# A change to a kernel

A Trainium2 kernel in raw Bass. Each change is traced through the code before it is run; then its result is given, and at the end why.

## The inputs

From the reference program:

~~~python
D_MODEL = 2048
BATCH = 1
SEQ = 512
DEPTH = 1
DEC_BATCH = 8
DEC_SEQ = 8
PAST_LEN = 512
PAGE_SIZE = 128
H_RET = 8
DK_RET = 128
DV_RET = 256
RET_CHUNK = 128
H_SB = 8
D_SB = 128
SB_BLOCK = 128
SB_BIAS_INIT = -8.0
ROPE_BASE = 10000.0
EPS_RMS = 1e-6
EPS_GN = 1e-5
W_RET_QK = H_RET * DK_RET
W_RET_V = H_RET * DV_RET
W_SB = H_SB * D_SB
SPLITS = (W_RET_QK, W_RET_QK, W_RET_V, W_RET_V, W_SB, W_SB, W_SB, W_SB, D_MODEL, D_MODEL)
IN_COLS = 2 * W_RET_QK + 2 * W_RET_V + 4 * W_SB + 2 * D_MODEL
kernel_name = 'retention_stickbreaking_gated_hybrid_step'
_drawn_inputs = setup_inputs
def setup_inputs(seed: int = 0) -> dict:
    key = jax.random.key(seed)
    ks = jax.random.split(key, 14)
    n_pages = PAST_LEN // PAGE_SIZE
    n_used = DEC_BATCH * n_pages
    n_pool = n_used + n_used // 4
    f32 = jnp.float32
    x_prompt = jax.random.normal(ks[0], (BATCH, SEQ, D_MODEL), f32)
    x_sample = jax.random.normal(ks[1], (DEC_BATCH, DEC_SEQ, D_MODEL), f32)
    state_ret = 0.5 * jax.random.normal(ks[2], (DEPTH, DEC_BATCH, H_RET, DK_RET, DV_RET), f32)
    cache_sb_k = jax.random.normal(ks[3], (DEPTH, n_pool, PAGE_SIZE, H_SB, D_SB), f32)
    cache_sb_v = jax.random.normal(ks[4], (DEPTH, n_pool, PAGE_SIZE, H_SB, D_SB), f32)
    page_table = jax.random.permutation(ks[5], n_pool)[:n_used].reshape(DEC_BATCH, n_pages).astype(jnp.int32)
    norm_gain = 1.0 + 0.01 * jax.random.normal(ks[6], (DEPTH, D_MODEL), f32)
    w_in = jax.random.normal(ks[7], (DEPTH, D_MODEL, IN_COLS), f32) * D_MODEL ** -0.5
    sb_bias = SB_BIAS_INIT + 0.1 * jax.random.normal(ks[13], (DEPTH, H_SB), f32)
    ret_gn_gain = 1.0 + 0.01 * jax.random.normal(ks[8], (DEPTH, W_RET_V), f32)
    w_ret_proj = jax.random.normal(ks[9], (DEPTH, W_RET_V, D_MODEL), f32) * W_RET_V ** -0.5
    w_sb_proj = jax.random.normal(ks[10], (DEPTH, W_SB, D_MODEL), f32) * W_SB ** -0.5
    w_out = jax.random.normal(ks[11], (DEPTH, D_MODEL, D_MODEL), f32) * D_MODEL ** -0.5
    final_norm_gain = 1.0 + 0.01 * jax.random.normal(ks[12], (D_MODEL,), f32)
    return {'x_prompt': x_prompt, 'x_sample': x_sample, 'state_ret': state_ret,
            'cache_sb_k': cache_sb_k, 'cache_sb_v': cache_sb_v, 'page_table': page_table,
            'norm_gain': norm_gain, 'w_in': w_in, 'sb_bias': sb_bias, 'ret_gn_gain': ret_gn_gain,
            'w_ret_proj': w_ret_proj, 'w_sb_proj': w_sb_proj, 'w_out': w_out,
            'final_norm_gain': final_norm_gain}
def setup_inputs(seed=0):
    import zlib
    import numpy as np
    out = dict(_drawn_inputs(seed))
    spreads = {}
    factors = {'cache_sb_k': 8.0,
     'cache_sb_v': 8.0,
     'norm_gain': 3.785,
     'sb_bias': 8.0,
     'ret_gn_gain': 8.0,
     'w_sb_proj': 8.0,
     'final_norm_gain': 5.807}
    for name, (base, spread) in spreads.items():
        noise = np.random.default_rng([zlib.crc32(name.encode()), seed]).standard_normal(out[name].shape)
        drawn = base * np.exp(spread * noise) if base else spread * noise
        out[name] = __import__('jax').numpy.asarray(drawn.astype(out[name].dtype))
    for name, factor in factors.items():
        out[name] = (out[name] * factor).astype(out[name].dtype)
    return out
~~~

## The kernel

This version passes the check below. Parts that the changes do not touch are left out, as marked.

~~~python
from contextlib import ExitStack
import numpy as np
import concourse.bass as bass
from concourse import mybir
F32 = mybir.dt.float32
F32R = mybir.dt.float32r
I32 = mybir.dt.int32
ALU = mybir.AluOpType
ACT = mybir.ActivationFunctionType
P = 128
D_MODEL = 2048
SEQ = 512
NB, TS = 8, 8
NS = NB * TS
T = SEQ + NS
# ... lines 16 to 25 left out
EPS_RMS, EPS_GN = 1e-6, 1e-5
# ... lines 27 to 35 left out
_PAIR = dict(a11_in=16, a21_in=16, a22_in=16, a12_in=16, sum_made=4, hi_made=7, lo_made=7, prod=7, comb=7, p1_copied=1)
# ... lines 37 to 40 left out
PER_SB = {k: 2 * v for k, v in _PAIR.items()} | dict(
    z_act0=6, z_act1=1, z_act2=1, z_act3=5, z_dve1=5, z_dve2=5, z_dve3=4, z_read0=6, z_read1=6, z_read2=6, z_read3=9,
    qs=1, zq_ready=2, o_ev=1, lh_done=4, ll_done=3, w_ln=4, l_raw=3, l_ready=3, x_raw=3, x_ready=3, a_ready=4,
    kn=2, vn=2, s_masked=2, ls_low=1, k_out=32, v_out=32, br=1, b_out=16, gate_raw=1, ln_made=1, sig_made=1,
    **{f"k_in{b}": 64 for b in range(8)}, **{f"v_in{b}": 64 for b in range(8)})
PER_PSB = per(4, act0=2, act1=2, m_ready=4, m_out0=32, m_out1=32)
PER_RET = {k: 3 * v for k, v in _PAIR.items()} | dict(
    z_act0=1, z_dve0=5, z_dve1=3, z_act1=2, z_dve2=3, z_act2=1, z_dve3=3, z_read0=6, z_read1=5, z_read2=4, z_read3=3, stat=3,
    on=6, kd=1, qd=1, p_ready=1, km=1, s_ready=1, st_in0=64, st_in1=64, st_new=4, st_out0=64, st_out1=64, r_ready=1, r_out=16,
    rvn=2, rot=1, tab_in=16, tab_used=1, gain_in=16, gain_used=1, s_out=16, gate_raw=1, ln_made=1, sig_made=1, ks_made=1, swapped=2)
# ... lines 51 to 70 left out
    def past(self, name, k):
        v = self.value(name) + k
        if not (isinstance(v, int) and v <= 0):
            self.eng.wait_ge(self.sems[name], v)
# ... lines 75 to 81 left out
        _, _, each, before = self.loop
# ... lines 83 to 87 left out
def build(nc, x_prompt, x_sample, state_ret, cache_k, cache_v, page_table, norm_gain, w_in, sb_bias, gn_gain,
# ... lines 89 to 91 left out
    with ctx:
# ... lines 93 to 96 left out
        S = {n: ctx.enter_context(nc.semaphore(n)) for n in names}
# ... lines 98 to 105 left out
        XH, _ = sb("XH", [P, KT, T], F32R)
        XL, _ = sb("XL", [P, KT, T], F32R)
        t_at = top[0]
        TH, tl_at = sb("TH", [P, 3, 8, HALF], F32R)
        TL, _ = sb("TL", [P, 3, 8, HALF], F32R)
        raw_at = top[0]
        RAW, _ = sb("RAW", [P, 5, 8, P])
        HI, _ = sb("HI", [P, 3, 8, P], F32R)
        LO, _ = sb("LO", [P, 3, 8, P], F32R)
        IDENT, _ = sb("IDENT", [P, P])
        SBB, _ = sb("SBB", [P, H])
        BIAS, _ = sb("BIAS", [P, 1])
        PT, _ = sb("PT", [1, NB * PAGES], I32)
        SSQ, _ = sb("SSQ", [P, 8])
        RSTD, _ = sb("RSTD", [P, 8])
        ws = top[0]
        XN, _ = sb("XN", [P, 5, D_MODEL], at=t_at)
        JUNK, _ = sb("JUNK", [P, D_MODEL], at=raw_at + 2 * 4096)
        QK_, at = sb("QK_", [P, 2, T], at=ws)
        VG, at = sb("VG", [P, 2, T], at=at)
        KN, _ = sb("KN", [P, 5, P], at=at)
        GS_T, _ = sb("GS_T", [P, 2, T], at=at)
        LH, at = sb("LH", [P, ZS0], F32R, at=at)
        NGB, _ = sb("NGB", [P, D_MODEL], at=at)
        RLR, _ = sb("RLR", [P, 8, T], at=at)
        RLB, _ = sb("RLB", [P, 8, T], F32R, at=at)
        KV, at = sb("KV", [P, NB, 4 * P], at=at)
        UO, _ = sb("UO", [P, 2, P], at=at)
        OV, _ = sb("OV", [P, 2, P], at=at)
        ZQ, at = sb("ZQ", [P, 4 * P], at=at)
        RHB, _ = sb("RHB", [P, 8, T], F32R, at=at)
        T1R, _ = sb("T1R", [P, 8, HALF], at=at)
        NGR, _ = sb("NGR", [1, D_MODEL], at=at)
        ZZ, at = sb("ZZ", [P, ZW + 24], at=at)
        LO_, _ = sb("LO_", [P, ZS0], F32R, at=at)
# ... lines 141 to 149 left out
        TLR, _ = sb("TLR", [P, 3, 8, HALF], at=tl_at)
# ... lines 151 to 155 left out
        RTT, _ = sb("RTT", [P, 2, T], at=at)
# ... lines 157 to 162 left out
        RVT, _ = sb("RVT", [P, 2, T], at=at)
# ... lines 164 to 168 left out
        KD, _ = sb("KD", [P, 4, P], at=at)
        VREP, _ = sb("VREP", [P, 2, 2, 4, 4, TS], at=at)
        VHI, _ = sb("VHI", [P, 2, DV], F32R, at=at + 2048)
        VALL, _ = sb("VALL", [P, 2, DV], at=at + 4096)
# ... lines 173 to 175 left out
        KREP, _ = sb("KREP", [P, 2, 4, 4, TS], at=at)
# ... lines 177 to 202 left out
        GT, _ = sb("GT", [P, 2, T], at=t_at + 50688)
# ... lines 204 to 227 left out
        def _(sp):
# ... lines 229 to 344 left out
            gates_out(d_gs, 0, QK_, 0)
# ... lines 346 to 360 left out
            for k in range(2, 4):
                weights(w_sb[0], k * P, 0)
                if k == 3:
                    gates_out(d_gs, 4, QK_, 0)
# ... lines 365 to 550 left out
        def _(pe):
# ... lines 552 to 623 left out
            def product(n, oper=OPER, hook=None):
                xh, xl = oper[n]
                to, w = BANK[INTO[n]], SLOT[n]
                if n == 0:
                    t.past("comb", -2)
                if n == 2:
                    t.past("comb", -1)
                if n == 3:
                    t.past("comb", 0)
                if n == 4:
                    t.past("p1_copied", 1)
                if n == 5:
                    t.past("comb", 2)
                if n == 6:
                    t.past("comb", 4)
# ... lines 639 to 651 left out
            def pair(after, oper=OPER, hook=None):
# ... lines 653 to 657 left out
                t.skip("comb", 7)
# ... lines 659 to 690 left out
            def sb_attention(q):
                if q == 0:
                    pe.wait_ge(S["h0_ev"], 2)
                    for g, blocks in enumerate(((0,), (1,), (2, 3))):
                        t.room(f"z_read{g}")
                        for j in blocks:
                            o, n = BLK[j]
                            c = o - SEG[g][0]
                            mm = pe.matmul(Z[g][:, c:c + n], QK_[:, 1, j * P:(j + 1) * P], QK_[:, 0, j * P:SEQ],
# ... lines 700 to 702 left out
                    pe.matmul(Z[3][0:NS, 0:NS], QK_[:, 1, SEQ:T], QK_[:, 0, SEQ:T], start=True, stop=True)\
# ... lines 704 to 708 left out
                if q == 1:
                    pe.wait_ge(S["h0_ev"], 4)
                    t.past("comb", 0)
# ... lines 712 to 739 left out
                if q == 9:
                    t.take("a_ready", 3)
                    t.take("vn", 2)
                    t.room("z_read2")
                    for j, (o, n) in enumerate(BLK):
                        mm = pe.matmul(Z[2][:, SEQ - n:SEQ], VN[:, j, :], ZZ[:, o:o + n], start=j == 0, stop=j == 3)
                    mm.then_inc(S["z_dve2"], 1)
                if q == 9:
                    t.take("ls_low")
                    t.skip("lh_done")
                    t.room("z_read3")
                    for m, part in ((0, 0), (1, 0), (1, 512), (0, 512)):
                        mm = pe.matmul(Z[3][:, 64 * m:320], MATSR[:, m, :], LO_[:, part + 192 * (1 - m):part + 512 - 256 * m],
                                       start=m == 0 and part == 0, stop=m == 0 and part == 512)
                    mm.then_inc(S["z_dve3"], 1)
                if q == 11:
                    t.take("a_ready")
                    t.room("z_read3")
                    for g in range(2):
                        for c in range(PAGES + 1):
                            for j in range(4):
                                b = 4 * g + j
                                if c == 0:
                                    t.take(f"v_in{b}", 64)
                                a0 = (ZS0 + c * NS if c < PAGES else ZN0) + b * TS
                                mm = pe.matmul(Z[3][32 * j:32 * j + 32, g * P:(g + 1) * P], ZZ[:, a0:a0 + 32],
                                               KV[:, b, c * P:(c + 1) * P] if c < PAGES else VN[:, 4, :],
                                               start=c == 0, stop=c == PAGES)
                    mm.then_inc(S["z_dve3"], 1)
                if q == 12:
                    t.take("o_ev")
                    t.room("z_read3")
                    for g in range(2):
                        mm = transpose(Z[3][:, g * P:(g + 1) * P], OV[:, g, :])
                    mm.then_inc(S["z_dve3"], 1)
            def new_keys():
                t.room("z_read0")
                for j in range(4):
                    mm = transpose(Z[0][:, j * P:(j + 1) * P], QK_[:, 1, j * P:(j + 1) * P])
                mm.then_inc(S["z_act0"], 1)
                t.room("z_read1")
                t.settle()
                transpose(Z[1][0:NS, 0:P], QK_[:, 1, SEQ:T]).then_inc(S["z_dve1"], 1)
            def sb_head(first, new):
                for u in range(2):
                    def after(n):
                        if first and u == 0 and n in (0, 2):
# ... lines 787 to 796 stand in the diff
            first_tile()
            for q in range(4, 16):
                quarter(XH, XL, q % 4 * 4, q % 4 == 0, q % 4 == 3, "act")
                if q == 9:
                    pe.wait_ge(S["h0_ev"], 2)
                    new_keys()
            t.reach("acc_read0")
            sb_head(True, True)
            with pe.Fori(2, H) as i:
                t.enter(i, 2, PER_SB)
                sb_head(False, True)
                t.leave(H - 2)
            sb_head(False, False)
            pair(nothing)
            t.past("comb", -2)
            slot[0] += 2
            for q in range(2):
                pe.wait_ge(S["lows_made"], 6 + 2 * q)
                quarter(RHB, RLB, 4 * q, q == 0, q == 1, "act")
            t.past("comb", 0)
            for p in range(3):
                unit(RHB, RLB, 0, "act", units=1)
            with pe.Fori(1, 4) as i:
                t.enter(i, 1, PER_PSB)
                for p in range(4):
                    unit(RHB, RLB, 0, "act", units=1)
                t.leave(3)
            def chunk_outputs(g):
                if g == 0:
                    t.take("p_ready")
                    t.take("qd")
                    t.take("s_ready")
                t.room(f"z_read{g}")
                for c in (2 * g, 2 * g + 1):
                    o = Z[g][:, (c % 2) * DV:(c % 2 + 1) * DV]
                    mm = pe.matmul(o, PR[:, c, :], RVN[:, c, :], start=True, stop=c == 0)
                    if c:
                        mm = pe.matmul(o, QD[:, c - 1, :], SP_[:, c - 1, :], start=False, stop=True)
                mm.then_inc(S[f"z_dve{g}"], 1)
            def sample_rows(g):
                t.take("st_in0", 32)
                t.take("st_in1", 32)
                if g == 0:
                    t.take("km")
                    t.room("z_read3")
                out = Z[3][:, g * DV:(g + 1) * DV]
                for m in range(2):
                    pe.matmul(out, POP[:, m, g, :, :].rearrange("p b n -> p (b n)"), VOP[:, m, :], start=m == 0, stop=False)
                for j in range(4):
                    b = 4 * g + j
                    mm = pe.matmul(out[32 * j:32 * j + 32, :], QM[:, b * TS:b * TS + 32], ST[:, j // 2, j % 2, :],
                                   start=False, stop=True)
                if g == 1:
                    mm.then_inc(S["z_dve3"], 1)
            def sample_states(g):
                t.room("z_read2")
                t.room("z_read0")
                for k in range(2):
                    for j, z in ((2 * g, 2), (2 * g + 1, 0)):
                        mm = pe.matmul(Z[z][:, k * DV:(k + 1) * DV], KOP[32 * j:32 * j + 32, k, :],
                                       VOP[32 * j:32 * j + 32, k, :], start=True, stop=True)
                        if k == 1:
                            mm.then_inc(S[f"z_dve{z}"], 1)
            def normed_back(g):
                if g == 0:
                    t.take("on", 4)
                t.room(f"z_read{g}")
                for c in range(4):
# ... lines 865 to 878 stand in the diff
                    t.settle()
                    for q in range(4):
                        mm = transpose(Z[3][:, q * P:(q + 1) * P], ON[:, 4 + q // 2, q % 2 * P:(q % 2 + 1) * P])
                    mm.then_inc(S["z_dve3"], 1)
            def values_by_token():
                t.past("comb", 0)
                for g, z in ((0, 2), (1, 1)):
                    t.room(f"z_read{z}")
                    for c in range(4):
                        mm = transpose(Z[z][:, c * P:(c + 1) * P], RVT[:, g, c * P:(c + 1) * P])
                    mm.then_inc(S[f"z_act{z}"], 1)
            def sample_values():
                t.skip("swapped")
                t.take("swapped")
                t.room("z_read0")
                for q in range(4):
                    mm = transpose(Z[0][:, q * P:(q + 1) * P],
                                   VREP[:, q % 2, q // 2, :, :, :].rearrange("p b c n -> p (b c n)"))
                mm.then_inc(S["z_act0"], 1)
            def query_key():
                t.take("rot")
                t.room("z_read0")
                for c in range(4):
                    mm = pe.matmul(Z[0][:, c * P:(c + 1) * P], RQK[:, 1, c * P:(c + 1) * P],
                                   RQK[:, 0, c * P:(c + 1) * P], start=True, stop=True)
                mm.then_inc(S["z_dve0"], 1)
                t.room("z_read1")
                for c in range(4):
                    mm = transpose(Z[1][:, c * P:(c + 1) * P], RQK[:, 1, c * P:(c + 1) * P])
                mm.then_inc(S["z_act1"], 1)
                t.room("z_read3")
                t.settle()
                keys = [KREP[:, g, :, :, :].rearrange("p b c n -> p (b c n)") for g in range(2)]
                queries = RQK[:, 0, SEQ:T].rearrange("p (b m n) -> p m b n", b=4, m=2)
                for g in range(2):
                    pe.matmul(Z[3][:, g * 32:(g + 1) * 32].rearrange("p (b n) -> p b n", b=4), keys[g],
                              queries[:, g, :, :], start=True, stop=True)
                for g in range(2):
                    mm = transpose(Z[3][:, (1 + g) * P:(2 + g) * P], keys[g])
                mm.then_inc(S["z_dve3"], 1)
            def chunk_states():
                t.take("kd")
                t.take("rvn", 2)
                for z, cc in ((1, (0, 1)), (2, (2, 3))):
                    t.room(f"z_read{z}")
                    for c in cc:
                        mm = pe.matmul(Z[z][:, (c % 2) * DV:(c % 2 + 1) * DV], KD[:, c, :], RVN[:, c, :],
# ... lines 926 to 956 left out
            t.past("comb", -2)
# ... lines 958 to 960 left out
            t.past("comb", 0)
# ... lines 962 to 970 left out
            def back(k, src):
                t.past("comb", 0)
# ... lines 973 to 1009 left out
            for pos, n in enumerate(LAST):
                xh, xl = OPER_M[n]
                to, w = BANK[0 if pos == 6 else INTO[n]], SLOT[pos]
                if pos == 0:
                    t.past("comb", -2)
                if pos == 2:
                    t.past("comb", -1)
                if pos == 3:
                    t.past("p1_copied", 1)
                if pos == 4:
                    t.past("comb", 2)
                if pos == 6:
                    t.past("comb", 3)
# ... lines 1023 to 1026 left out
                if pos == 5:
                    t.past("comb", 4)
# ... lines 1029 to 1035 left out
            t.past("comb", 7)
            rows_back(1)
        @block.scalar
        def _(act):
# ... lines 1040 to 1051 left out
            for n in range(6):
                if n < 5:
# ... lines 1054 to 1057 left out
                    act.activation(RSTD[0:rows, n:n + 1], SSQ[0:rows, n:n + 1], ACT.Ln, scale=1.0 / D_MODEL,
                                   bias=EPS_RMS)
                    act.drain()
                    act.activation(RSTD[0:rows, n:n + 1], RSTD[0:rows, n:n + 1], ACT.Exp, scale=-0.5)\
# ... lines 1062 to 1094 left out
            def pair(dst, ready, after, first=False, made=0):
# ... lines 1096 to 1105 left out
                t.skip("comb", 7)
            def log_one_plus(temp, x):
                t.past("comb", 0)
                act.activation(temp[:, :, :], x[:, :, :], ACT.Abs)
                act.drain()
                act.activation(temp[:, :, :], temp[:, :, :], ACT.Exp, scale=-1.0)
                act.drain()
                act.activation(temp[:, :, :], temp[:, :, :], ACT.Ln, bias=1.0).then_inc(S["ln_made"], 1)
            def sigmoid(buf):
                t.take("gate_raw")
                act.activation(buf[:, :, :], buf[:, :, :], ACT.Exp).then_inc(S["sig_made"], 1)
            def gate_parts(n, prev, temp, to):
                if n == 2:
                    log_one_plus(temp, prev)
                if n == 5:
                    sigmoid(to)
# ... lines 1122 to 1125 left out
            def softplus(lo, hi_, parts):
                act.activation(LL[:, lo:hi_], ZZ[:, lo:hi_], ACT.Abs)
                act.drain()
                act.activation(LL[:, lo:hi_], LL[:, lo:hi_], ACT.Exp, scale=-1.0)
                act.drain()
                act.activation(LL[:, lo:hi_], LL[:, lo:hi_], ACT.Ln, bias=1.0).then_inc(S["w_ln"], parts)
# ... lines 1132 to 1138 left out
            def logits_back(g):
                t.take("z_act3")
                act.activation(ZZ[:, ZS0:ZN0].rearrange("p (c b t) -> p c b t", c=PAGES, b=NB)
                               [:, :, 4 * g:4 * g + 4, :],
                               Z[3][:, :].rearrange("p (c b s) -> p c b s", c=PAGES, b=4)[:, :, :, 0:TS],
                               ACT.Identity, scale=SCALE, bias=BIAS[:, 0:1])
                act.drain().then_inc(S["z_read3"], 1)
            def weights_of(j):
                o, n = SEG[j]
                t.take("x_ready")
                act.activation(ZZ[:, o:o + n], ZZ[:, o:o + n], ACT.Exp).then_inc(S["a_ready"], 1)
            def sb_attention(n, a):
                if n == 2:
                    act.activation(BIAS[:, 0:1], SBB[:, bass.ds(a, 1)], ACT.Copy)
                    act.drain()
                    for g, (o, m) in enumerate(SEG):
                        t.take(f"z_act{g}")
                        act.activation(ZZ[:, o:o + m], Z[g][:, 0:m], ACT.Identity, scale=SCALE, bias=BIAS[:, 0:1])
                        act.drain().then_inc(S[f"z_read{g}"], 1)
                    t.take("z_act3")
                    act.activation(ZZ[0:NS, ZN0:ZW], Z[3][0:NS, 0:NS], ACT.Identity, scale=SCALE,
                                   bias=BIAS[0:NS, 0:1])
                    act.activation(QS[:, 0:NS], QK_[:, 0, SEQ:T], ACT.Copy).then_inc(S["qs"], 1)
# ... lines 1162 to 1170 left out
                        act.activation(LH[:, o:o + m], LL[:, o:o + m], ACT.Copy).then_inc(S["lh_done"], 1)
                if n == 5:
                    query_logits(0)
                    t.past("comb", 0)
                    t.room("b_out", 16)
                    act.activation(GG[:, :], VG[:, 1, :], ACT.Abs)
                    act.drain()
                    act.activation(GG[:, :], GG[:, :], ACT.Exp, scale=-1.0)
                    act.drain()
                    act.activation(GG[:, :], GG[:, :], ACT.Ln, bias=1.0).then_inc(S["ln_made"], 1)
                if n == 6:
                    even_keys(4)
                    logits_back(0)
                if n == 7:
                    even_keys(6)
                    weights_of(0)
                if n == 8:
                    query_logits(1)
                    weights_of(1)
                    t.take("gate_raw")
                    act.activation(GG[:, :], GG[:, :], ACT.Exp).then_inc(S["sig_made"], 1)
                if n == 9:
                    logits_back(1)
                    act.drain()
                    softplus(ZS0, ZW, 1)
                    weights_of(2)
                    t.take("s_masked")
                    act.activation(LO_[:, 512:1024], LL[:, 0:512], ACT.Copy).then_inc(S["lh_done"], 1)
                if n == 11:
                    t.take("s_masked")
                    act.activation(ZZ[:, ZS0:ZN0], ZZ[:, ZS0:ZN0], ACT.Exp)
                    act.activation(ZZ[0:NS, ZN0:ZW], ZZ[0:NS, ZN0:ZW], ACT.Exp).then_inc(S["a_ready"], 1)
            def new_keys():
                t.take("z_act0")
                act.activation(KN[:, 0:4, :], Z[0][:, :].rearrange("p (n d) -> p n d", n=4), ACT.Copy)\
                    .then_inc(S["kn"], 1)
                act.drain().then_inc(S["z_read0"], 1)
            def x_high(to, raw, k):
                act.wait_ge(S["t_raw"], k)
                act.activation(to, raw, ACT.Copy).then_inc(S["rh_done"], 1)
            def nothing():
                pass
            def sb_head(a, new, first=False):
                for u, dst in enumerate((QK_, VG)):
                    def after(n):
                        if first and 7 * u + n == 2:
                            act.wait_ge(S["zz_set"], 1)
# ... lines 1218 to 1225 stand in the diff
                    evacuate(0, QK_[:, 0, :])
                if q == 7:
                    x_high(TH[:, 1], TLR[:, 1], 2)
                    evacuate(1, QK_[:, 1, :])
                if q == 8:
                    x_high(TH[:, 0], TLR[:, 0], 3)
                if q == 10:
                    x_high(TH[:, 2], TLR[:, 2], 4)
                    new_keys()
                if q == 11:
                    evacuate(0, VG[:, 0, :])
                if q < 12:
                    split()
                if q == 12:
                    hi(0, True)
                if q == 14:
                    act.wait_ge(S["w_free1"], 4)
                    x_high(x_part(0, 1), T1R[:, :, :], 4)
                if q == 15:
                    evacuate(1, VG[:, 1, :])
            t.skip("h0_ev", 4)
            sb_head(0, True, True)
            with act.Fori(2, H) as i:
                t.enter(i, 2, PER_SB)
                sb_head(i - 1, True)
                t.leave(H - 2)
            sb_head(H - 1, False)
            def first_out():
                t.take("g_out0", 16)
            def branch_high(k):
                act.activation(RHB[:, k:k + 2, :], RLR[:, k:k + 2, :], ACT.Copy).then_inc(S["rh_done"], 1)
            def beside_third(n):
                gate_parts(n, VG, GS_T, VG)
                if n == 5:
                    act.wait_ge(S["rl_in"], 64)
                    act.wait_ge(S["v_out"], 32 * H)
                    branch_high(0)
                    branch_high(2)
            pair(QK_, first_out, beside_third)
            splits[0] += 2
            t.past("prod", -1)
            split()
            split()
            branch_high(4)
            branch_high(6)
            t.past("prod", 0)
            split()
            t.take("g_out1", 16)
            for k in range(16):
# ... lines 1275 to 1277 left out
                if k == 0:
                    log_one_plus(GS_T, QK_)
                if k == 1:
                    sigmoid(QK_)
# ... lines 1282 to 1288 left out
            def rstd(lo, hi_):
                t.take("stat")
                act.activation(RS5[:, lo:hi_], MV[:, lo:hi_, 1], ACT.Ln, bias=EPS_GN)
                act.drain()
                act.activation(RS5[:, lo:hi_], RS5[:, lo:hi_], ACT.Exp, scale=-0.5)
                act.activation(NM5[:, lo:hi_], MV[:, lo:hi_, 0], ACT.Copy, scale=-1.0)
                act.drain()
                for c in range(lo, hi_):
                    act.activation(NM5[:, c:c + 1], NM5[:, c:c + 1], ACT.Copy, scale=RS5[:, c:c + 1])
                act.drain()
            def apply_norm(lo, hi_, g):
                rstd(lo, hi_)
                for c in range(lo, hi_):
                    act.activation(ON[:, c, :], Z[g][:, (c - lo) * DV:(c - lo + 1) * DV], ACT.Identity,
                                   scale=RS5[:, c:c + 1], bias=NM5[:, c:c + 1]).then_inc(S["on"], 1)
# ... lines 1304 to 1313 left out
            def ret_new(n):
                if n == 9:
                    t.past("comb", 0)
# ... lines 1317 to 1320 left out
                if n == 16:
                    t.past("comb", 0)
# ... lines 1323 to 1331 left out
                if n == 17:
# ... lines 1333 to 1341 left out
                    act.activation(VALL[:, :, :], rows, ACT.Copy, scale=TAB[:, T_MV:T_MV + 1]).then_inc(S["ks_made"], 1)
                    act.drain().then_inc(S["z_read0"], 1)
                if n == 19:
                    t.take("z_act1")
                    act.activation(KD[:, :, :], Z[1][:, :].rearrange("p (n d) -> p n d", n=4), ACT.Copy,
                                   scale=TAB[:, T_KP:T_KP + 1]).then_inc(S["kd"], 1)
                    act.drain().then_inc(S["z_read1"], 1)
            def head(a):
                for u, dst in enumerate((RQK, RVT, RG)):
# ... lines 1351 to 1359 left out
                    def after(n):
                        if u == 0:
                            if a is None:
                                gate_parts(n, RG, RTT, RG)
                            else:
                                gate_parts(n, RG, RT, RT)
# ... lines 1366 to 1370 left out
            for k in range(3, 8):
# ... lines 1372 to 1378 left out
                def after(n):
                    if k > 3:
                        gate_parts(n, (RG, RQK)[k % 2], RTT, (RG, RQK)[k % 2])
# ... lines 1382 to 1387 left out
            for u in range(8):
# ... lines 1389 to 1397 left out
                def after(n):
                    if u == 0:
                        gate_parts(n, RG, RT, RT)
                    else:
                        gate_parts(n, GR_TO[u - 1], RTT if u < 3 else RT, GR_TO[u - 1])
# ... lines 1403 to 1420 left out
            def merge_body(c0, first, last):
                for p in range(4):
# ... lines 1423 to 1429 left out
                    if first and p == 1:
                        sigmoid(RG)
# ... lines 1432 to 1469 left out
            def scales(lo_, hi_):
                t.take("sq_sum")
                act.activation(RSTD[:, lo_:hi_], SSQ[:, lo_:hi_], ACT.Ln, scale=1.0 / D_MODEL, bias=EPS_RMS)
                act.drain()
                act.activation(RSTD[:, lo_:hi_], RSTD[:, lo_:hi_], ACT.Exp, scale=-0.5)
                act.drain().then_inc(S["rs_f"], 1)
            def scaled(n):
                act.activation(HH[:, n, :], HH[:, n, :], ACT.Copy, scale=RSTD[:, n:n + 1]).then_inc(S["y_act"], 1)
# ... lines 1478 to 1505 left out
        def _(dve):
# ... lines 1507 to 1556 left out
            def finish(dst):
                t.past("prod", -1)
                dve.tensor_tensor(dst[:, 1, 0:HALF], dst[:, 1, 0:HALF], BANK[2], ALU.add).then_inc(S["comb"], 1)
                t.past("prod", 0)
                dve.tensor_tensor(dst[:, 0, HALF:T], dst[:, 0, HALF:T], BANK[3], ALU.add).then_inc(S["comb"], 1)
# ... lines 1562 to 1575 left out
            def pair(dst, last, after, made=0):
# ... lines 1577 to 1594 left out
                dve.tensor_tensor(dst[:, 0, HALF:T], dst[:, 0, 0:HALF], BANK[1], ALU.add).then_inc(S["comb"], 1)
# ... lines 1596 to 1599 left out
                dve.tensor_tensor(dst[:, 1, 0:HALF], dst[:, 0, HALF:T], BANK[2], ALU.add).then_inc(S["comb"], 1)
# ... lines 1601 to 1604 left out
                dve.tensor_tensor(dst[:, 1, HALF:T], dst[:, 1, 0:HALF], BANK[3], ALU.add).then_inc(S["comb"], 1)
                dve.tensor_tensor(dst[:, 0, HALF:T], dst[:, 0, HALF:T], BANK[3], ALU.add).then_inc(S["comb"], 1)
# ... lines 1607 to 1609 left out
                dve.tensor_tensor(dst[:, 0, 0:HALF], dst[:, 0, 0:HALF], BANK[0], ALU.add).then_inc(S["comb"], 1)
# ... lines 1611 to 1613 left out
            def argument(to, temp, x):
                t.take("ln_made")
                dve.scalar_tensor_tensor(to[:, :, :], x[:, :, :], 0.0, temp[:, :, :], ALU.min, ALU.subtract)\
                    .then_inc(S["gate_raw"], 1)
            def gate_parts(n, prev, temp):
                if n == 4:
                    argument(prev, temp, prev)
                    t.skip("sig_made")
# ... lines 1622 to 1657 left out
            def sb_attention(n):
# ... lines 1659 to 1670 left out
                if n == 7:
                    t.take("ln_made")
                    dve.scalar_tensor_tensor(GG[:, :], VG[:, 1, :], 0.0, GG[:, :], ALU.min, ALU.subtract)\
                        .then_inc(S["gate_raw"], 1)
                if n == 8:
                    less_later(2)
                if n == 9:
                    t.take("w_ln")
                    dve.scalar_tensor_tensor(LL[:, 256:512], ZZ[:, ZS0:ZN0], 0.0, LL[:, ZS0:ZN0], ALU.max, ALU.add)
                    dve.scalar_tensor_tensor(LL[:, 192:256], ZZ[:, ZN0:ZW], 0.0, LL[:, ZN0:ZW], ALU.max, ALU.add)
                    dve.drain()
                    dve.tensor_tensor(LL[:, 192:256], LL[:, 192:256], KEEP[:, 0, :], ALU.mult)
                    for c in (2, 1, 0):
                        dve.drain()
                        ins = dve.tensor_tensor(LL[:, c * NS:(c + 1) * NS], LL[:, 320 + c * NS:320 + (c + 1) * NS],
                                                LL[:, (c + 1) * NS:(c + 2) * NS], ALU.add)
                    ins.then_inc(S["s_masked"], 1)
                    t.take("sig_made")
                    dve.tensor_tensor(GG[:, :], GG[:, :], VG[:, 1, :], ALU.mult)
                    dve.drain()
                    t.skip("lh_done", 3)
                    t.take("lh_done")
                    dve.tensor_tensor(LO_[:, 0:512], LL[:, 0:512], LO_[:, 512:1024].bitcast(F32), ALU.subtract)\
                        .then_inc(S["ls_low"], 1)
                if n == 10:
                    t.take("z_dve3")
                    dve.tensor_tensor(ZZ[:, ZS0:ZN0], ZZ[:, ZS0:ZN0], Z[3][:, 64:320], ALU.subtract)
                    dve.tensor_tensor(ZZ[0:NS, ZN0:ZW], ZZ[0:NS, ZN0:ZW], Z[3][0:NS, 0:NS], ALU.subtract)
                    dve.drain().then_inc(S["z_read3"], 1)
                    dve.tensor_tensor(ZZ[0:NS, ZN0:ZW], ZZ[0:NS, ZN0:ZW], KEEP[0:NS, 1, :], ALU.min)\
                        .then_inc(S["s_masked"], 1)
                    t.take("z_dve2")
                    dve.tensor_tensor(GG[:, 0:SEQ], Z[2][:, :], GG[:, 0:SEQ], ALU.mult)
                    dve.drain().then_inc(S["z_read2"], 1)
                if n == 12:
                    t.take("z_dve3")
                    dve.tensor_copy(OV[:, :, :], Z[3][:, 0:256].rearrange("p (g d) -> p g d", g=2))\
                        .then_inc(S["o_ev"], 1)
                    dve.drain().then_inc(S["z_read3"], 1)
                if n == 13:
                    t.take("z_dve3")
                    by_sample = "p (b t) -> p b t"
                    dve.tensor_tensor(GG[:, SEQ:T].rearrange(by_sample, b=NB),
                                      Z[3][:, 0:256].rearrange("p (b s) -> p b s", b=NB)[:, :, 0:TS],
                                      GG[:, SEQ:T].rearrange(by_sample, b=NB), ALU.mult).then_inc(S["br"], 1)
                    dve.drain().then_inc(S["z_read3"], 1)
            def sb_head(new, first=False):
                for u, dst in enumerate((QK_, VG)):
                    def after(n):
                        sb_attention(7 * u + n)
# ... lines 1721 to 1727 stand in the diff
                    split()
                if q == 1:
                    dve.drain()
                    rebuild(T1R[:, :, :], 0, 0)
                if q == 2:
                    rebuild(TLR[:, 1], 0, 1)
                if q == 3:
                    rebuild(TLR[:, 0], 1, 1)
                if q == 4:
                    x_difference(T1R[:, :, :], TLR[:, 1], T1R[:, :, :])
                if q == 5:
                    x_difference(TLR[:, 1], TLR[:, 0], TLR[:, 1])
                if q == 6:
                    x_difference(TLR[:, 0], TLR[:, 0], T1R[:, :, :])
                if q == 7:
                    rebuild(TLR[:, 2], 1, 0)
                if q == 8:
                    x_difference(TLR[:, 2], TLR[:, 2], TLR[:, 0])
                if q in (9, 10, 11):
                    k = (1, 0, 2)[q - 9]
                    x_low(TL[:, k], TLR[:, k], TH[:, k])
                if q == 12:
                    new_keys()
            dve.wait_ge(S["vecs"], 48)
            dve.memset(QS[:, NS:NS + 24], 0.0)
            dve.memset(VN[:, 4, :], 0.0)
            lo(0)
            sums()
            x_low(x_part(0, 1, True), T1R[:, :, :], x_part(0, 1))
            dve.drain()
            dve.memset(ZZ[:, ZN0:ZW + 24], 0.0).then_inc(S["zz_set"], 1)
            dve.drain()
            sb_head(True, True)
            with dve.Fori(2, H) as i:
                t.enter(i, 2, PER_SB)
                sb_head(True)
                t.leave(H - 2)
            sb_head(False)
            def branch_low(k):
                t.take("rh_done")
                dve.tensor_tensor(RLB[:, k:k + 2, :], RLR[:, k:k + 2, :], RHB[:, k:k + 2, :].bitcast(F32), ALU.subtract)\
                    .then_inc(S["lows_made"], 1)
            def beside_third(n):
                gate_parts(n, VG, GS_T)
                if n == 5:
                    branch_low(0)
                    branch_low(2)
            pair(QK_, VG, beside_third)
# ... lines 1776 to 1780 left out
            finish(QK_)
            split()
            for k in range(16):
# ... lines 1784 to 1786 left out
                if k == 1:
                    argument(QK_, GS_T, QK_)
# ... lines 1789 to 1811 left out
                dve.drain().then_inc(S["z_read2"], 1)
            def normalise(lo_, hi_, zb):
                for c in range(lo_, hi_):
                    dve.bn_stats(STAT[:, c, :], zb[:, (c - lo_) * DV:(c - lo_ + 1) * DV])
                dve.drain()
                for c in range(lo_, hi_):
                    ins = dve.bn_aggr(MV[:, c, :], STAT[:, c, :])
                ins.then_inc(S["stat"], 1)
            def sample_state(j):
                s = j % 2
                z = 2 - 2 * s
                t.take(f"z_dve{z}")
                dve.scalar_tensor_tensor(ST[:, s, :, :], ST[:, s, :, :], TAB[:, T_G8:T_G8 + 1],
                                         Z[z][:, :].rearrange("p (k e) -> p k e", k=2), ALU.mult, ALU.add)\
                    .then_inc(S["st_new"], 1)
                dve.drain().then_inc(S[f"z_read{z}"], 1)
                if j == 3:
                    dve.drain().then_inc(S["tab_used"], 1)
            def gated(g):
                t.take(f"z_dve{g}")
                dve.tensor_tensor(RT[:, g, 0:SEQ], Z[g][:, :], RG[:, g, 0:SEQ], ALU.mult)
                dve.drain().then_inc(S[f"z_read{g}"], 1)
            def gated_samples():
                t.take("z_dve3")
                for g in range(2):
                    by_token = Z[3][:, g * P:(g + 1) * P]
                    by_token = bass.AP(by_token.tensor, by_token.offset,
                                       [list(by_token.ap[0]), [2 * P, 2], [32, 4], [1, TS]])
                    groups = "p (m k t) -> p m k t"
                    ins = dve.tensor_tensor(RT[:, g, SEQ:T].rearrange(groups, k=4, t=TS), by_token,
                                            RG[:, g, SEQ:T].rearrange(groups, k=4, t=TS), ALU.mult)
                ins.then_inc(S["r_ready"], 1)
                dve.drain().then_inc(S["z_read3"], 1)
            def ret_attention(n):
                if n == 0:
                    prompt_states()
                if n == 3:
                    t.take("z_dve0")
                    normalise(0, 2, Z[0])
                if n == 4:
                    t.take("z_dve1")
                    normalise(2, 4, Z[1])
                if n == 5:
                    sample_state(0)
                    sample_state(1)
                if n in (8, 9):
                    gated(n - 8)
# ... lines 1859 to 1864 stand in the diff
                    gated_samples()
                if n == 20:
                    t.take("r_out", 16)
            def rotary(part):
                if part == 0:
                    t.take("swapped")
                    t.skip("swapped")
                    dve.tensor_tensor(RTT[:, :, :], RTT[:, :, :], one(RCS[:, 1, :]).broadcast_to([P, 2, T]), ALU.mult)
                if part == 1:
                    dve.tensor_tensor(RQK[:, :, :], RQK[:, :, :], one(RCS[:, 0, :]).broadcast_to([P, 2, T]), ALU.mult)
                    dve.drain()
                if part == 2:
                    dve.tensor_tensor(RQK[:, :, :], RQK[:, :, :], RTT[:, :, :], ALU.add).then_inc(S["rot"], 1)
            def ret_new(n):
                if n in (10, 11, 12):
                    rotary(n - 10)
                if n == 19:
                    t.take("tab_in", 16)
                    t.take("z_dve0")
                    dve.tensor_tensor(PR[:, :, :], Z[0][:, :].rearrange("p (c n) -> p c n", c=4),
                                      one(TAB[:, T_DP:T_DP + P]).broadcast_to([P, 4, P]), ALU.mult)\
                        .then_inc(S["p_ready"], 1)
                    dve.drain().then_inc(S["z_read0"], 1)
                    t.take("z_dve3")
                    dve.tensor_tensor(PSF[:, :, :], Z[3][:, 0:64].rearrange("p (g n) -> p g n", g=2),
                                      one(TAB[:, T_DS:T_DS + 32]).broadcast_to([P, 2, 32]), ALU.mult)
                    rows = Z[3][:, P:3 * P].rearrange("p (g d) -> p g d", g=2)
                    dve.tensor_scalar(KHI[:, :, :], rows, TAB[:, T_KC:T_KC + 1], None, ALU.mult)
                    dve.tensor_scalar(KALL[:, :, :], rows, TAB[:, T_KR:T_KR + 1], None, ALU.mult)
                    dve.drain().then_inc(S["z_read3"], 1)
                    dve.tensor_copy(PSH[:, :, :], PSF[:, :, :])
                    dve.tensor_scalar(PSA[:, :, :], PSF[:, :, :], TAB[:, T_KM:T_KM + 1], None, ALU.mult)
                    dve.drain()
                    for g in range(2):
                        own = "p (a b n) -> p a b n"
                        dve.scalar_tensor_tensor(POP[:, g, :, g:g + 3:2, 0:TS],
                                                 PSH[:, g, :].rearrange(own, a=2, b=2).bitcast(F32), TAB[:, T_SK:T_SK + 1],
                                                 PSA[:, g, :].rearrange(own, a=2, b=2), ALU.mult, ALU.add)
                    dve.scalar_tensor_tensor(KOP[:, :, :], KHI[:, :, :].bitcast(F32), TAB[:, T_SK:T_SK + 1], KALL[:, :, :],
                                             ALU.mult, ALU.add)
                    t.take("ks_made")
                    dve.scalar_tensor_tensor(VOP[:, :, :], VHI[:, :, :].bitcast(F32), TAB[:, T_SV:T_SV + 1], VALL[:, :, :],
                                             ALU.mult, ALU.add)
                    dve.drain().then_inc(S["km"], 1)
            def head(a):
                for u, dst in enumerate((RQK, RVT, RG)):
                    def after(n):
                        if a is None and u == 0:
                            gate_parts(n, RG, RTT)
# ... lines 1914 to 1919 left out
            for k in range(3, 8):
                def after(n):
                    if k > 3:
                        gate_parts(n, (RG, RQK)[k % 2], RTT)
# ... lines 1924 to 1933 left out
            for u in range(8):
                def after(n):
                    if u:
                        gate_parts(n, GR_TO[u - 1], RTT if u < 3 else RT)
# ... lines 1938 to 2085 left out
            def last_sum(to, a, b, done):
                t.past("prod", done)
                dve.tensor_tensor(to, a, b, ALU.add).then_inc(S["comb"], 1)
# ... lines 2089 to 2135 left out
        def _(pool):
# ... lines 2137 to 2147 left out
            def sb_attention():
                for g in range(3):
                    mask(LL, 0.0, "l_raw", "l_ready", g)
                for o, n in SEG:
                    t.take("lh_done")
                    pool.tensor_tensor(LO_[:, o:o + n], LL[:, o:o + n], LH[:, o:o + n].bitcast(F32), ALU.subtract)\
                        .then_inc(S["ll_done"], 1)
                t.skip("lh_done")
                for g in range(3):
                    mask(ZZ, NO, "x_raw", "x_ready", g)
            with pool.Fori(0, H) as i:
                t.enter(i, 0, PER_SB)
                sb_attention()
# ... lines 2161 to 2240 left out
~~~

## The check

Each version is built for the chip and then run in the instruction-level simulator with its race detector on. The run must end, and the outputs must be finite and agree with the reference within bounds. A version can fail by a data race, a semaphore race, a deadlock, NaN or inf, wrong values, a read of memory that it has not written, or a refusal by the build. The simulator fills memory that was never written with NaN and refuses most reads of bytes that still belong to an earlier tile.

## Change 1, to the kernel above

~~~diff
--- before.py
+++ after.py
@@ -787,10 +787,10 @@
                             pe.wait_ge(S["lows_made"], 3 + n // 2)
                         if first and u == 0 and n == 1:
                             t.reach("acc_read1")
-                        sb_attention(7 * u + n)
-                        if new and 7 * u + n == 8:
+                        if new and 7 * u + n == 9:
                             t.past("comb", 0)
                             new_keys()
+                        sb_attention(7 * u + n)
                     pair(after)
             def nothing(n):
                 pass
@@ -865,14 +865,16 @@
                     mm = transpose(Z[g][:, c * P:(c + 1) * P], ON[:, c, g * P:(g + 1) * P])
                 mm.then_inc(S[f"z_dve{g}"], 1)
             def ret_attention(n):
-                if n in (1, 2):
-                    chunk_outputs(n - 1)
+                if n == 2:
+                    chunk_outputs(0)
+                    chunk_outputs(1)
                 if n in (2, 10):
                     sample_rows(n // 10)
                 if n in (4, 10):
                     sample_states(n // 10)
-                if n in (6, 7):
-                    normed_back(n - 6)
+                if n == 7:
+                    normed_back(0)
+                    normed_back(1)
                 if n == 15:
                     t.take("on", 2)
                     t.room("z_read3")
@@ -1218,8 +1220,17 @@
                         sb_attention(7 * u + n, a)
                         if new and 7 * u + n == 10:
                             new_keys()
-                        if not new and u == 1:
-                            gate_parts(n, QK_, GS_T, QK_)
+                        if not new and u == 1 and n == 2:
+                            t.past("comb", 0)
+                            act.activation(GS_T[:, :, :], QK_[:, :, :], ACT.Abs)
+                            act.drain()
+                        if not new and u == 1 and n == 3:
+                            act.activation(GS_T[:, :, :], GS_T[:, :, :], ACT.Exp, scale=-1.0)
+                            act.drain()
+                        if not new and u == 1 and n == 4:
+                            act.activation(GS_T[:, :, :], GS_T[:, :, :], ACT.Ln, bias=1.0).then_inc(S["ln_made"], 1)
+                        if not new and u == 1 and n == 6:
+                            sigmoid(QK_)
                     pair(dst, nothing, after, first and u == 0, 1 if first and u == 0 else 0)
             for q in range(16):
                 if q == 3:
@@ -1721,7 +1732,7 @@
                         if new and 7 * u + n == 10:
                             new_keys()
                         if not new and u == 1:
-                            gate_parts(n, QK_, GS_T)
+                            gate_parts(n - 1, QK_, GS_T)
                     pair(dst, None if first and u == 0 else (VG, QK_)[u], after, 1 if first and u == 0 else 0)
             for q in range(16):
                 if q < 12:
@@ -1859,6 +1870,7 @@
                 if n == 12:
                     t.take("z_dve3")
                     normalise(4, 6, Z[3])
+                if n == 15:
                     sample_state(2)
                     sample_state(3)
                 if n == 16:
~~~

### Trace

**Step 1. The diff, hunk by hunk.**
- PE `sb_head`: `new_keys()` moves from hook 8, after `sb_attention(8)`, to hook 9, before `sb_attention(9)`. Touches QK_[:,1], Z[0], Z[1], `comb`, `z_act0`, `z_dve1`, `z_read0`, `z_read1`.
- PE `ret_attention`: `chunk_outputs(0)` moves from 1 to 2, `normed_back(0)` from 6 to 7. Touches Z[0], Z[1], `z_dve0`, `z_dve1`.
- ACT `sb_head`, last head, u=1: `gate_parts` is unrolled as Abs at 2, Exp at 3, Ln at 4, sigmoid at 6. Touches GS_T, QK_, `ln_made`, `gate_raw`, `sig_made`.
- DVE `sb_head`: `gate_parts(n - 1, ...)`, so `argument` runs at 5, not 4.
- DVE `ret_attention`: `sample_state(2)` and `(3)` move from 12 to 15. Touches Z[2], Z[0], ST, TAB, `st_new`, `tab_used`, `z_read2`, `z_read0`.

**Step 2. PE order around `new_keys`.** Old order of bank uses: attention 8, `new_keys`, attention 9. New order: attention 8, `new_keys`, attention 9, with the hook boundary and its product work now before `new_keys`. Attention 9 uses Z[2] and Z[3] only (`z_dve2`, `z_dve3`), so each bank sees the same sequence and each `room` and `take` counter advances in the same order.

**Step 3. Is QK_ complete and still intact at hook 9?** The hook is u=1, n=2. `t.past("comb", 0)` is retained, and `t.skip("comb", 7)` stands in `pair`, so within the u=1 pair the base counts the QK_ pair's seven sums. Product 3 makes the same `t.past("comb", 0)`, so hook 2 asks for nothing unusual. The next overwrite of QK_ is in the following head's u=0. ACT and DVE consume these transposes at hook 10 (`t.take("z_act0")` in ACT; the DVE body is left out), one hook after PE. PE 9 to DVE 10 already exists for `z_dve2` and `z_dve3`. ACT hook 9, which feeds `a_ready` to PE 9, needs no new keys, so no cycle appears there.

**Step 4. KN against LH.** KN, GS_T and LH start at the same address. ACT still writes KN at hook 10, so moving the PE transpose does not bring the KN write forward.

**Step 5. `chunk_outputs(0)` at hook 2.** Old order: chunk 0, chunk 1, `sample_rows(0)`. New order: the same, all at hook 2. Each chunk does `t.room(f"z_read{g}")` on its own bank, and chunk 1 does not wait for a reader of chunk 0. The first printed reader is DVE n=3, `t.take("z_dve0")`, then n=4 `t.take("z_dve1")`. Could DVE at 3 block something PE needs before its hook 2? The stick-breaking path has this exact pattern: PE 9 (u=1, n=2) feeds DVE 10 (u=1, n=3). `p_ready`, `qd` and `s_ready` are merely taken later.

**Step 6. `normed_back(0)` at hook 7.** Its order before `normed_back(1)` holds. `t.take("on", 4)` is later, and `t.room("z_read0")` waits for `sample_state(1)` at DVE 5. The reader is `gated(0)` at DVE 8, with `gated(1)` at 9. PE 7 is u=1, n=0: product 0 waits `comb` -2, the previous pair's fifth sum, made before the last two, which `finish` adds. Nothing printed makes PE hook 7 wait on DVE hook 8. The interior of DVE `pair` is partly left out, so the distance of one hook rests on PE 9 to 10, 11 to 12 and 12 to 13, which share the loop.

**Step 7. The ACT unrolling.** Abs follows `t.past("comb", 0)` as in `log_one_plus`. A drain follows Abs and another follows Exp, so the same-engine read-after-write on GS_T is covered although hooks now lie between. Ln increments `ln_made` once, as before. GS_T has 2 × 576 words and lies over LH; its first write stays at hook 2 after attention 9, so that overwrite is no earlier. No KN write follows, since `new` is false.

**Step 8. The handshake of the gate.** Sequence: ACT 4 `ln_made`, DVE 5 `argument` gives `gate_raw`, ACT 6 `sigmoid` takes it. Does ACT have a hook 6? `if n == 6: even_keys(4)` is called with 7·0+6, so it does. The earlier GG gate uses the same counters: `ln_made` at 5, `gate_raw` at 7, `sig_made` at 8, and DVE's `take("sig_made")` at 9. The new gate comes later in all of these, so counter order holds. DVE reaches n=5 after `sb_attention(12)`, which needs PE 11, which needs ACT 11's `a_ready`; ACT 11 runs its attention before Ln. No wait there depends on ACT 6.

**Step 9. Is a DVE gate part lost by `n - 1`?** The argument now ranges over -1 to 5. The printed part is `if n == 4`, reached at hook 5, with its `skip("sig_made")`. The value is a plain sigmoid stored in QK_, so no product is implied. Lines after 1621 are left out; a part at 6 would be lost, but none is shown.

**Step 10. QK_ and GS_T afterwards.** The next ACT pair runs `first_out`, `t.take("g_out0", 16)`, so the rewrite of QK_ awaits its store. GS_T is rewritten at that pair's hook 2, after ACT took `gate_raw`, which follows DVE's read. The SP wait behind `gates_out` is left out.

**Step 11. `sample_state(2)`, `(3)` at 15.** PE fills Z[2] and Z[0] in `sample_states(1)` at hook 10. DVE does `t.take("z_dve2")`, then raises `z_read2`, and after that does `t.take("z_dve0")` and raises `z_read0`. A PE reuse of either bank must pass `t.room`, so data cannot be overwritten early. `values_by_token` reuses Z[2] and needs RVT's last sum, hence u=2, hook 14 or later. `sample_values` needs `swapped`, then ACT 17 reads Z[0]. `query_key` feeds DVE 19. A wait by PE 15 or 16 on DVE 15 resembles PE 9 on DVE 9 (`ls_low`) and PE 12 on DVE 12 (`o_ev`). The exact PE hooks are left out.

**Step 12. ST and TAB.** PE's read of ST at 10 precedes the DVE write through `z_dve2` and `z_dve0`. `tab_used` is still raised by a drain after j=3, so the old T_G8 is read before release. The printed uses of the next table are ACT 17 and DVE 19, with `take("tab_in", 16)` at 19. The open point is where SP waits for `st_new` and `tab_used`: if it does so ahead of weights that DVE needs before hook 15, a deadlock follows. Those lines are left out.

**Step 13. `normalise(4, 6)`** stays at 12, so `stat` for the last group rises no later, and PE 15's `on` is not held by the moved states. `gated_samples` at 16 follows DVE 15 without sharing a bank.

**Step 14. Weighing.** No printed line gives a race, lost count or stale read. The riskiest new access is the late read of Z[2] and Z[0] at DVE 15; `t.room("z_read2")` and `t.room("z_read0")` close the overwrite. The remaining danger is a hang through an unseen wait of SP or PE on that late read. The forecast is a pass.

Verdict before the run: it passes the check (chance of passing: 69 in 100).

### Result

The version passed the check. It also gave the right result on a Trainium2 chip.

## Why change 1 passed

A near version failed with a data race:

~~~text
RaceCondition: Single-core race (core 0)
READ(GS_T_67) without proper synchronization with prior op WRITE(GS_T_67) which is Activation instruction #454, but this READ is only synchronized with Activation instructions through #451.
Prior Instruction I-11871 : ACT Activation wait:S[comb]>=105 out=[dt.float32@GS_T_67_set:[[1152, 128], [1, 1152]]] in=[dt.float32@QK__64_set:[[1152, 128], [1, 1152]], 0, 1, 0] func=ActivationFunctionType.Abs 
Current Instruction I-11877 : ACT Activation out=[dt.float32@GS_T_67_set:[[1152, 128], [1, 1152]]] in=[dt.float32@GS_T_67_set:[[1152, 128], [1, 1152]], 0, -1, 0] func=ActivationFunctionType.Exp 
~~~

From that version to this one:

~~~diff
--- before.py
+++ after.py
@@ -1224,6 +1224,8 @@
                             t.past("comb", 0)
                             act.activation(GS_T[:, :, :], QK_[:, :, :], ACT.Abs)
+                            act.drain()
                         if not new and u == 1 and n == 3:
                             act.activation(GS_T[:, :, :], GS_T[:, :, :], ACT.Exp, scale=-1.0)
+                            act.drain()
                         if not new and u == 1 and n == 4:
                             act.activation(GS_T[:, :, :], GS_T[:, :, :], ACT.Ln, bias=1.0).then_inc(S["ln_made"], 1)
~~~

The easiest place to break is the unrolled `log_one_plus` on ACT. Abs at n=2 writes all 1152 words per partition of `GS_T`; Exp at n=3 reads and rewrites them in place; Ln at n=4 does so again. All three stay on one queue, but issue order does not complete the earlier write. The `act.drain()` after Abs and the one after Exp order each pair, as the two drains inside `log_one_plus` did before the change.

The near version lacked exactly those two lines. Its message names the first pair: Abs, I-11871, is Activation instruction #454, while Exp, I-11877, is synchronised only through #451. Exp into Ln lacked its drain as well; the message does not name that pair.

The deciding rule comes from the message and the Trainium skill's PSUM page, which says a drain waits for the engine to go fully idle. Its VectorE page adds that the automatic flush after a VectorE operation does not make a same-engine read-after-write safe.

Across engines, Ln raises `ln_made`, `argument` takes it before reading `GS_T` and raises `gate_raw`, and `sigmoid` takes that before touching `QK_`. The chip result was right for this version; no chip run of the near version is shown.

The trace in hindsight. Step 7 decided it: it named a drain after Abs and another after Exp as the cover for `GS_T` across hooks, and the near run shows the need for the first pair. Step 8 closed the handshake with DVE.

No step that the verdict rests on proves false. Step 12's list of the printed uses of the next table is short: ACT 19 also reads `TAB`, as the scale of `KD`.

Step 14 ranked the late read of `Z[2]` and `Z[0]` at DVE 15 as riskiest, while the near fault lay in step 7's lines. Steps 5 and 6 rested on a pattern of hook distances, and steps 9 to 12 left unseen lines open: later DVE gate parts, SP's waits around `gates_out`, `st_new` and `tab_used`, and the exact PE hooks. The pass shows that none of these stops the run or spoils the outputs.

To carry over. When a chain of in-place ACT operations is split over several hooks, check that every write of the shared buffer is still followed by a drain, or by a semaphore wait that covers that write, before the next operation on that engine reads it.
